# A change to a kernel

A Trainium2 kernel in raw Bass. Each change is traced through the code before it is run; then its result is given, and at the end why.

## The inputs

From the reference program:

~~~python
D_MODEL = 1024
BATCH = 1
SEQ = 256
DEPTH = 2
BLOCK = 128
EPS = 1e-6
NEG = -1e30
MLA_HEADS = 8
MLA_Q_RANK = 256
MLA_KV_RANK = 128
MLA_NOPE = 64
MLA_ROPE = 32
MLA_V = 64
MLA_WIDTH = MLA_HEADS * MLA_V
ROPE_THETA = 10000.0
SWA_HEADS = 8
SWA_KV_HEADS = 2
SWA_GROUP = SWA_HEADS // SWA_KV_HEADS
SWA_HEAD_DIM = 64
SWA_WINDOW = 128
SWA_WIDTH = SWA_HEADS * SWA_HEAD_DIM
SWA_KV_WIDTH = SWA_KV_HEADS * SWA_HEAD_DIM
DIFF_HEADS = 4
DIFF_HEAD_DIM = 64
DIFF_WIDTH = DIFF_HEADS * 2 * DIFF_HEAD_DIM
REL_BUCKETS = 32
REL_MAX_DIST = 128
REL_HEADS = SWA_HEADS + DIFF_HEADS
N_BRANCH = 3
IN_SPLITS = (MLA_Q_RANK, MLA_KV_RANK, MLA_ROPE, MLA_WIDTH,
             SWA_WIDTH, SWA_KV_WIDTH, SWA_KV_WIDTH, SWA_WIDTH,
             DIFF_WIDTH, DIFF_WIDTH, DIFF_WIDTH, DIFF_WIDTH,
             N_BRANCH * D_MODEL)
IN_COLS = sum(IN_SPLITS)
N_EVEN = (DEPTH + 1) // 2
N_ODD = DEPTH // 2
LRU_WIDTH = D_MODEL // 2
LRU_BLOCKS = 8
LRU_BLOCK = LRU_WIDTH // LRU_BLOCKS
TOP_K = 2
def setup_inputs(seed=0):
    out = dict(first_inputs(seed))
    for name, value in second_inputs(seed + 1).items():
        if name != "x":
            out[name + "_2"] = value
    return out
def setup_inputs(seed=0):
    import zlib
    import numpy as np
    out = dict(_drawn_inputs(seed))
    spreads = {}
    factors = {'g_q': 4.65,
     'sink': 8.0,
     'norm_mix_2': 2.936,
     'norm_ffn_2': 2.77,
     'norm_final_2': 8.11,
     'ev_ga_b_2': 8.0,
     'ev_gx_b_2': 8.0,
     'ev_f_b_2': 15.131,
     'od_gate_b_2': 5.156,
     'od_head_norm_2': 4.667}
    for name, (base, spread) in spreads.items():
        noise = np.random.default_rng([zlib.crc32(name.encode()), seed]).standard_normal(out[name].shape)
        drawn = base * np.exp(spread * noise) if base else spread * noise
        out[name] = __import__('jax').numpy.asarray(drawn.astype(out[name].dtype))
    for name, factor in factors.items():
        out[name] = (out[name] * factor).astype(out[name].dtype)
    return out
~~~

## The kernel

This version passes the check below. Parts that the changes do not touch are left out, as marked.

~~~python
from contextlib import ExitStack
import numpy as np
import concourse.bass as bass
from concourse import mybir
F32 = mybir.dt.float32
F32R = mybir.dt.float32r
I32 = mybir.dt.int32
U32 = mybir.dt.uint32
ALU = mybir.AluOpType
ACT = mybir.ActivationFunctionType
AX_X = mybir.AxisListType.X
P = 128
# ... lines 13 to 18 left out
def shape_constants(S):
# ... lines 20 to 44 left out
    before = (j < i)
    flip = np.eye(P)[::-1]
    iota = np.tile(np.arange(P)[None, :], (P, 1))
    out = dict(ident=np.eye(P), onehot=onehot, window=window, cos=cos, sin=sin, rot=rot, causal=causal,
               chunkmask=chunkmask, restart=restart, pick=pick, before=before,
               flip=flip, iota=iota)
# ... lines 51 to 53 left out
        self.known, self.counts = known, {}
    def tick(self, sem, *step, by=1):
        self.counts[sem.name] = self.counts.get(sem.name, 0) + by
        self.counts[(sem.name, *step)] = self.counts[sem.name]
        return by
    def when(self, sem, *step):
        return self.known.get((sem.name, *step), 1)
def two_blocks(nc, A, C, out, known):
    _, S, D = A["x"].shape
    L = A["w_in"].shape[0]
    KD, NT = D // P, S // P
    FF = A["ev_ffn_w1_2"].shape[2]
    NE, _, FE = A["od_exp_w1_2"].shape[1:]
    SLOT, RING = 2176, 6
    ticks = Ticks(known)
    tick, when = ticks.tick, ticks.when
# ... lines 70 to 80 left out
    def sem(name):
        return ctx.enter_context(nc.semaphore(name))
# ... lines 83 to 103 left out
    ident = sb("ident", P)
    mean = {n: sb(f"mean{n}", P) for n in (1024, 256, 128)}
    vecs = sb("vecs", 192)
# ... lines 107 to 113 left out
    sbias = sb("sbias", 2 * NT * S, within=dense)
    probsT = sb("probsT", 2, NT, S, within=dense)
    zeros_sb = split(sbias, 2 * NT * S)[:, 0:512]
    sbias = split(sbias, 2, NT, S)
    tmp = sb("tmp", 2, S, within=dense)
# ... lines 119 to 131 left out
    before, iota = mean[256], mean[128]
    flat = place(3 * KD * S)
    gates = split(flat, 24, S)
    table_up, lines = split(flat[:, 0:12 * 384], 12, 384), flat[:, 4608:5120]
    flip, onehot_sb, window_sb = flat[:, 5120:5248], flat[0:32, 5248:5760], None
    table = place(12, 384)
# ... lines 138 to 141 left out
    rowsA, rowsB = cq_flat[:, 0:P], cq_flat[:, P:2 * P]
# ... lines 143 to 145 left out
    qb, kb, vb = place(4, S), place(S), place(NT, P)
    xin = place(8 * S)
    qkc = split(xin, 8, S)
    xin = split(xin, NT, D)
    qc, kc = qkc[:, 0:4], qkc[:, 4:8]
# ... lines 151 to 154 left out
    ada_sum, ada_product = place(2, S), place(KD, S)
# ... lines 156 to 194 left out
    NA = rows[-1][3]
# ... lines 196 to 199 left out
    NB = rows[-1][3] - NA
    def vec(name, i, n=1):
        a = vec_at[name] + i
        return vecs[:, a:a + n]
# ... lines 204 to 208 left out
    c_act, c_t = few(8), few(8)
    modsum, mod, gain, gpost = few(24), few(24), few(8), few(8)
# ... lines 211 to 213 left out
    lamv, lamp, lame = split(few(4 * L), 4, L), few(2 * L), few(2 * L)
    nlam, gsub = few(L), few(L)
    mx, nmx, den, rden, esink, scl = (split(few(8), 4, 2) for _ in range(6))
    fb, eps = few(1), few(1)
# ... lines 218 to 223 left out
    item_expert, item_count = few(MAXI + 1), few(1)
    ssum = few(2)
# ... lines 226 to 232 stand in the diff
    psum_ready = sem("psum_ready")
    act_step, dve_step = sem("act_step"), sem("dve_step")
    x_ready, h_ready, sq_ready, rstd_ready = sem("x_ready"), sem("h_ready"), sem("sq_ready"), sem("rstd_ready")
    left_hi_ready, left_ready = sem("left_hi_ready"), sem("left_ready")
    piece_hi_ready, piece_ready = sem("piece_hi_ready"), sem("piece_ready")
    lame_ready, root_ready = sem("lame_ready"), sem("root_ready")
    vecs_ready, mod_ready, const_ready = sem("vecs_ready"), sem("mod_ready"), sem("const_ready")
    ada_ready, ada1_ready, ada1_step, modsum_ready, table_ready = \
        sem("ada_ready"), sem("ada1_ready"), sem("ada1_step"), sem("modsum_ready"), sem("table_ready")
# ... lines 242 to 258 left out
    stream = []
    where = {}
    loaded_at = []
    def item(key, src, shape=None, copies=None):
        n = len(stream)
        where[key] = n
        shape = shape or tuple(src.shape[1:])
        assert int(np.prod(shape)) <= SLOT
        at = (n % RING) * SLOT
        tile = split(ring[:, at:at + int(np.prod(shape))], *shape)
        copies = copies(tile) if copies else [(tile, src)]
        stream.append((tile, copies))
        loaded_at.append((loaded_at[n - RING] if n >= RING else 0) + 16 * len(copies))
# ... lines 272 to 283 stand in the diff
                 ("kvb", 1440, 1696), ("zb", 1696, 1952), ("zb1", 1952, 2208), ("qc", 2208, 2464),
                 ("qc1", 2464, 2720), ("kc", 2720, 2976), ("kc1", 2976, 3232), ("vc", 3232, 3488),
                 ("vc1", 3488, 3744), ("zc", 3744, 4000), ("zc1", 4000, 4256)]
        for key, a, b in edges:
# ... lines 288 to 300 left out
            if key == "za1":
# ... lines 302 to 304 left out
                    for k in range(2) for a_, b_, c_, d_ in ((0, 512, 0, HEAD), (512, 768, HEAD, HEAD + ROPE))])
                ukv = A["w_ukv"][l].rearrange("p (h d) -> p h d", d=2 * HEAD)
# ... lines 307 to 315 stand in the diff
                    item(("ada", l + 1, j), cols("w_ada", l + 1, 256 * j, 256 * j + 256))
            item(("gcols", l, i), cols("w_in", l, 4256 + 256 * i, 4512 + 256 * i))
# ... lines 318 to 324 left out
    for n, key in enumerate(EVEN_IN):
# ... lines 326 to 336 left out
    for n, key in enumerate(ODD_IN):
# ... lines 338 to 353 left out
        key, j = pieces[n]
# ... lines 355 to 358 left out
    written, freed_at = {}, {}
    def wrote(*key):
        tick(psum_ready, *key)
        return 1
    def psum(eng, *key):
        eng.wait_ge(psum_ready, when(psum_ready, *key))
        return bank[known.get(("bank", *key), 0)]
# ... lines 366 to 372 left out
    SCALE = {"a": float(HEAD + ROPE) ** -0.5, "b": HEAD ** -0.5, "c": HEAD ** -0.5, "f": HEAD ** -0.5}
# ... lines 374 to 391 left out
    def after(q):
# ... lines 393 to 405 left out
    scratch = nc.dram_tensor("scratch", (12, 512), F32, kind="Internal").ap()
    block = ctx.enter_context(nc.Block())
    @block.tensor
    def _(pe):
# ... lines 410 to 412 left out
        def claim(group, key, freed_by, *step):
            n = order[group][turn[group] % 4]
            turn[group] += 1
            if n in busy:
                pe.wait_ge(busy[n][0], busy[n][1])
            busy[n] = (freed_by, when(freed_by, *step))
            ticks.counts[("bank", *key)] = n
            return bank[n]
        def take(*key):
            n = where[key]
            pe.wait_ge(slot_loaded[n % RING], loaded_at[n])
            return stream[n][0]
        def release(*key):
            freed_at[where[key]] = (psum_ready, ticks.counts["psum_ready"])
        def chunk(key, group, freed_by, step, K, left, right, cols=S, rows=P, base=0, fresh=None):
# ... lines 428 to 434 left out
        def mean_square(key, n, scale, tile=sq, first=0):
            b = claim("gemm", ("ms", *key), rstd_ready, *key)
            for k in range(n):
                pe.wait_ge(sq_ready, when(sq_ready, *key, k))
                m = nc.tensor.matmul(b[:, 0:S], mean[scale], tile[:, first + k], start=(k == 0), stop=(k == n - 1))
            m.then_inc(psum_ready, wrote("ms", *key))
        def project(slot, key, n, freed_by, src=h, K=KD, first=0, fresh=None):
# ... lines 442 to 444 left out
        def project_tokens(slot, key, width, freed_by, src=h, K=KD, a=0):
# ... lines 446 to 450 left out
            m.then_inc(psum_ready, wrote(*key))
        def product(b, left, right, first, last):
# ... lines 453 to 461 left out
        def project_piece(item_key, j, key, freed_by, fresh=None):
# ... lines 463 to 468 left out
            m.then_inc(psum_ready, wrote(*key))
            release_piece(item_key, j)
        def project_tokens_pieces(item_key, key, freed_by):
# ... lines 472 to 476 left out
            for t in range(NT):
                for k in range(KD):
                    m = product(b[:, t * 256:t * 256 + 256],
                                [a[:, k, t * P:t * P + P] for a in (left_hi, left_lo)], [a[:, :, k] for a in w],
                                k == 0, k == KD - 1)
# ... lines 482 to 512 stand in the diff
            .then_inc(psum_ready, wrote("lines"))
        pe.wait_ge(consts_set, when(consts_set, "ones"))
        pe.wait_ge(const_ready, when(const_ready, "lamp"))
        b = claim("gemm", ("lams",), lame_ready, "lame")
        nc.tensor.matmul(b[:, 0:2 * L], ones_sb[0:HEAD, 0:P], lamp[0:HEAD, :], start=True, stop=True)\
            .then_inc(psum_ready, wrote("lams"))
        def scores(u):
# ... lines 520 to 527 left out
            elif br == "c":
                pe.wait_ge(proj_ready, when(proj_ready, "kc", l, i // 2))
            else:
                pe.wait_ge(proj_ready, when(proj_ready, "kf", 3))
                pe.wait_ge(clog_ready, when(clog_ready, "all"))
# ... lines 533 to 551 left out
        def turn_probs(u):
# ... lines 553 to 559 left out
            m.then_inc(psum_ready, wrote("t", br, l, i))
        def values(u):
# ... lines 562 to 579 left out
            m.then_inc(psum_ready, wrote("o", br, l, i))
        def run_units(us, between, ahead=0):
            for u in us[:ahead]:
                scores(u)
            for n in range(len(us) + 2):
# ... lines 585 to 589 left out
                    turn_probs(us[n - 1])
                if n > 1 and us[n - 2][3]:
# ... lines 592 to 598 stand in the diff
                    m = nc.tensor.matmul(b[:, 2 * a + j:2 * a + j + 1], sums[:, a, P * j:P * j + P], ones_sb[:, 0:1],
                                         start=True, stop=True)
# ... lines 601 to 618 stand in the diff
            w = take("ckv", l)
            project(w, ("ckv", l), 1, proj_ready)
            chunk(("kr", l), "gemm", proj_ready, ("kr", l), KD, lambda k: w[:, k, P:2 * P], lambda k: h[:, k])
            release("ckv", l)
            for j in range(2):
                key = "za" + "1" * j
                w = take(key, l)
                project(w, ("za", l), 2, z_ready, first=2 * j)
                release(key, l)
# ... lines 628 to 634 stand in the diff
                chunk(("qn", l, m_), "gemm", proj_ready, ("qn", l, m_), 2,
                      lambda k: w[:, k, P * m_:P * m_ + P], lambda k: cq[:, k])
# ... lines 637 to 648 left out
            for t in range(NT):
                b = claim("gemm", ("va", l, t), proj_ready, "va", l, t)
                nc.tensor.matmul(b, cq[:, 2, P * t:P * t + P], w[:, 1], start=True, stop=True)\
                    .then_inc(psum_ready, wrote("va", l, t))
            release("ukv", l)
            for i in range(2):
                key = "qb" + "1" * i
                w = take(key, l)
                project(w, ("qb", l), 2, proj_ready, first=2 * i)
                release(key, l)
            w = take("kvb", l)
            project(w, ("kb", l), 1, proj_ready)
            project_tokens(w, ("vb", l), P, proj_ready, a=P)
            release("kvb", l)
            for name in ("zb", "qc", "kc", "vc", "zc"):
                for j in range(2):
                    w = take(name + "1" * j, l)
                    if name == "vc":
                        project_tokens(w, ("vc", l, j), 256, proj_ready)
# ... lines 668 to 674 stand in the diff
                    slot[0] = take("gcols", l, n // 2)
                chunk(("gcols", l, n), "gemm", tanh_ready, ("gcols", l, n), KD,
# ... lines 677 to 685 left out
            for i in range(4):
                b = claim("gemm", ("ms", "sub", l, i), rstd_ready, "sub", l, i)
                pe.wait_ge(sq_ready, when(sq_ready, "sub", l, i, 0))
                nc.tensor.matmul(b[:, 0:S], mean[128], subsq[:, i], start=True, stop=True)\
                    .then_inc(psum_ready, wrote("ms", "sub", l, i))
# ... lines 691 to 839 left out
        for name, src, ready in (("h", h, None), ("x", x, None)):
# ... lines 841 to 866 left out
        def scatter():
            for r, n in enumerate(SC):
                t, half = divmod(r, 2)
# ... lines 870 to 881 left out
        m.then_inc(item_products, tick(item_products, by=max(span(item_products), 1)))
        ticks.counts[("item_products", "begin")] = ticks.counts["item_products"]
        count = pe.value_load(item_count[0:1, 0:1].bitcast(I32), min_val=NE, max_val=MAXI)
        with pe.Fori(0, count) as i:
# ... lines 886 to 901 left out
            def down(blk):
                pe.wait_ge(item_vector, at(item_vector, i, "hT", blk))
                for half in range(2):
# ... lines 905 to 912 left out
                    m.then_inc(item_products, tick(item_products, "half", q))
# ... lines 914 to 946 left out
    def _(act):
        def fetch(s, dst, src, **how):
            act.dma_start(dst, src, **how).then_inc(s, tick(s, by=16))
        for dst, ap, n, end in rows:
# ... lines 951 to 956 stand in the diff
        for n, name in enumerate(("lam_q1", "lam_k1", "lam_q2", "lam_k2")):
            fetch(loaded_bias, lamv[0:HEAD, n], A[name].rearrange("l d -> d l"),
# ... lines 959 to 962 left out
        fetch(loaded_tables, iota8, C["iota"][:, 0:8])
        fetch(loaded_tables, flip, C["flip"])
# ... lines 965 to 988 stand in the diff
                nc.scalar.activation(sq[:, k], src[:, k], ACT.Square).then_inc(sq_ready, tick(sq_ready, *key, k))
                behind(k)
        def piece_upper(n):
# ... lines 992 to 994 left out
            act.wait_ge(slot_loaded[i % RING], loaded_at[i])
# ... lines 996 to 1000 left out
        def left_upper(key, k, src, *ready):
            act.wait_ge(*ready)
            nc.scalar.activation(left_hi[:, k], src, ACT.Copy).then_inc(left_hi_ready, tick(left_hi_ready, *key, k))
# ... lines 1004 to 1007 left out
        def copy_out(key, dst, n=S):
            b = psum(act, *key)
            nc.scalar.activation(dst, b[0:dst.shape[0], 0:n], ACT.Copy).then_inc(proj_ready, tick(proj_ready, *key))
        def half_tanh(key, dst):
            b = psum(act, *key)
            nc.scalar.activation(dst, b[:, 0:S], ACT.Tanh, scale=0.5).then_inc(tanh_ready, tick(tanh_ready, *key))
        def exps(u):
# ... lines 1015 to 1018 left out
            for t in range(NT):
                s = src[:, S * t:S * t + S] if br == "a" else sbias[:, n % 2, t]
                m = nc.scalar.activation(probs[:, n % 4, t], s, ACT.Exp, bias=nmx[:, n % 4, t:t + 1],
                                         scale=SCALE["a"] if br == "a" else 1.0, accum_out=den[:, n % 4, t:t + 1])
# ... lines 1023 to 1052 left out
        def gate_share(l, n):
            half_tanh(("gcols", l, n), gates[:, n])
            if n in ADA_UNIT and l + 1 < L:
                modulation(l + 1, ADA_UNIT[n])
# ... lines 1057 to 1071 stand in the diff
                nc.scalar.activation(sq[:, c], b[:, 0:S], ACT.Square).then_inc(sq_ready, tick(sq_ready, *name))
                copy_out(key, cq[:, c])
            copy_out(("kr", l), krope)
            for c in range(4):
# ... lines 1076 to 1081 stand in the diff
                copy_out(("qr", l, c), qr[:, c])
            for c in range(4):
                copy_out(("kn", l, c), kn[:, c])
            for t in range(NT):
                copy_out(("va", l, t), va[:, t], n=512)
            for c in range(4):
                copy_out(("qb", l, c), qb[:, c])
            copy_out(("kb", l, 0), kb)
            copy_out(("vb", l), vb.rearrange("p a b -> p (a b)"))
            for c in range(4):
# ... lines 1092 to 1107 stand in the diff
            for c in range(4):
                root("sub", l, c, slot=c)
# ... lines 1110 to 1132 left out
        for i, (name, dst) in enumerate((("xr", conv[:, :, 3:3 + S]), ("yr", yr), ("qf", qf), ("kf", kf))):
# ... lines 1134 to 1136 left out
            if name == "xr":
# ... lines 1138 to 1141 left out
                nc.scalar.activation(lru_p, lru_p, ACT.Exp, scale=-1.0).then_inc(lru_act, tick(lru_act, "lam"))
# ... lines 1143 to 1164 left out
        nc.scalar.activation(ug, ug, ACT.Sqrt, scale=-1.0).then_inc(lru_act, tick(lru_act, "root"))
# ... lines 1166 to 1213 left out
        nc.scalar.activation(kintra, kintra, ACT.Exp, scale=-1.0).then_inc(gla_act, tick(gla_act, "exp"))
        act.wait_ge(gla_dve, when(gla_dve, "one"))
        nc.scalar.activation(kintra, kintra, ACT.Ln).then_inc(gla_act, tick(gla_act, "ln"))
        for hd in range(4):
# ... lines 1218 to 1222 left out
            for n in range(CHUNKS):
                nc.scalar.activation(kstate[:, hd, 64 * n:64 * n + 64], glog[:, hd, 64 * n:64 * n + 64], ACT.Exp,
                                     scale=-1.0, bias=glog[:, hd, 64 * n + 63:64 * n + 64])\
# ... lines 1226 to 1262 left out
        m.then_inc(item_scalar, tick(item_scalar, by=max(span(item_scalar), 1)))
# ... lines 1264 to 1271 left out
        with act.Fori(0, count) as i:
            for q, (w, blk, half) in enumerate(halves):
# ... lines 1274 to 1280 left out
                for step, n in after(q):
                    if step == "hid":
                        act.wait_ge(item_products, at(item_products, i, "half", nth[3, n, 1]))
# ... lines 1284 to 1293 left out
                    elif step == "xe":
                        for g in range(2):
                            act.wait_ge(item_products, at(item_products, i, "gather", g))
                            nc.scalar.activation(xe_hi[:, 4 * g:4 * g + 4].rearrange("p a b -> p (a b)"), bank[GB[g]],
                                                 ACT.Copy).then_inc(item_scalar, tick(item_scalar, "xe", g))
# ... lines 1299 to 1305 left out
        nc.scalar.activation(ssum, ssum, ACT.Sqrt, scale=1.0 / D, bias=eps).then_inc(last_scalar, tick(last_scalar, "root"))
    @block.vector
    def _(dve):
        V = nc.vector
        def link(m):
            m.then_inc(dve_step, tick(dve_step))
            dve.wait_ge(dve_step, ticks.counts["dve_step"])
        def bank_of(*key):
            return bank[known.get(("bank", *key), 0)]
        V.memset(ones_sb, 1.0).then_inc(consts_set, tick(consts_set, "ones"))
# ... lines 1316 to 1326 stand in the diff
        dve.wait_ge(vecs_ready, when(vecs_ready, "all"))
        link(V.scalar_tensor_tensor(c_act, c_t, 1.0, vec("c", 0, 8), ALU.add, ALU.mult))
        V.tensor_scalar(c_act, c_act, 0.5, None, ALU.mult).then_inc(vecs_ready, tick(vecs_ready, "c_act"))
# ... lines 1330 to 1336 stand in the diff
                dve.wait_ge(slot_loaded[n % RING], loaded_at[n])
                ws.append(stream[n][0])
            for k in range(KD):
                for a in range(2):
                    if k == 0:
                        m = V.tensor_scalar(sums[:, a], ws[a][:, k], c_act[:, k:k + 1], None, ALU.mult)
                    else:
                        dve.wait_ge(dve_step, when(dve_step, "ada", l, i, k - 1, a))
                        m = V.scalar_tensor_tensor(sums[:, a], ws[a][:, k], c_act[:, k:k + 1], sums[:, a],
                                                   ALU.mult, ALU.add)
                    if k < KD - 1:
                        m.then_inc(dve_step, tick(dve_step, "ada", l, i, k, a))
                    else:
                        m.then_inc(ada_ready, tick(ada_ready, l, i))
            for a in range(2):
# ... lines 1352 to 1357 stand in the diff
        V.tensor_tensor(lines[0:12, :], b[0:12, :], window_sb, ALU.add)\
            .then_inc(const_ready, tick(const_ready, "lines"))
        for l in range(L):
            for j in range(2):
                V.tensor_tensor(lamp[0:HEAD, 2 * l + j:2 * l + j + 1], lamv[0:HEAD, 2 * j, l:l + 1],
                                lamv[0:HEAD, 2 * j + 1, l:l + 1], ALU.mult)\
                    .then_inc(const_ready, tick(const_ready, "lamp"))
        dve.wait_ge(lame_ready, when(lame_ready, "lame"))
        for l in range(L):
            link(V.tensor_tensor(nlam[:, l:l + 1], lame[:, 2 * l + 1:2 * l + 2], lame[:, 2 * l:2 * l + 1], ALU.subtract))
# ... lines 1368 to 1374 stand in the diff
                .then_inc(rstd_ready, tick(rstd_ready, *key))
            dve.wait_ge(rstd_ready, when(rstd_ready, *key))
            return rstd[:, slot]
# ... lines 1378 to 1434 left out
        def run_units(us):
            for n in range(len(us) + 2):
                if n < len(us):
                    stats(us[n])
                if 0 < n <= len(us):
                    normalise(us[n - 1])
# ... lines 1441 to 1461 stand in the diff
            dve.wait_ge(proj_ready, when(proj_ready, "ckv", l, 0))
            for c in range(2):
# ... lines 1464 to 1468 left out
            def rotate(key, dst, *name):
# ... lines 1470 to 1472 left out
                V.tensor_tensor(dst, dst, tmp[:, 0], ALU.add).then_inc(rope_ready, tick(rope_ready, *name))
                dve.wait_ge(rope_ready, when(rope_ready, *name))
            rotate(("rotk", l), krope, "k", l)
            for c in range(2):
                rotate(("rotq", l, c), qr[:, c], "q", l, c)
            for c in range(4):
# ... lines 1479 to 1484 stand in the diff
                dve.wait_ge(oc_ready, when(oc_ready, "sq", l, c))
                link(V.scalar_tensor_tensor(o["c"][:, c], o["c"][:, c], gsub[:, l:l + 1], r, ALU.mult, ALU.mult))
# ... lines 1487 to 1504 left out
            for c in range(KD):
                V.tensor_tensor(x[:, c], x[:, c], yo[:, c], ALU.add).then_inc(x_ready, tick(x_ready, "l", l, c))
# ... lines 1507 to 1518 left out
        def normed(key, weights, parts=False):
# ... lines 1520 to 1760 left out
        m.then_inc(item_vector, tick(item_vector, by=max(span(item_vector), 1)))
# ... lines 1762 to 1764 left out
        def add(r, sem):
            t, half = divmod(r, 2)
            a = acc[:, t, 512 * half:512 * half + 512]
            V.tensor_tensor(a, bank[(2, 3, 6, 7)[r]], a, ALU.add).then_inc(sem, tick(sem, "add", r))
# ... lines 1769 to 1812 left out
                .then_inc(last_vector, tick(last_vector, "out", t))
# ... lines 1814 to 1845 stand in the diff
            w, blk, half = halves[q]
            dst = ring_slot(q)
            if w == 2:
                src, dst = w2[e, 2 * blk + half], split(dst, 2, D)
# ... lines 1850 to 1857 stand in the diff
                sp.dma_start(tile, src).then_inc(slot_loaded[n % RING], 16)
        sp.wait_ge(psum_ready, when(psum_ready, "ms", "gla", 3))
        for q in range(ERING - 2):
            load(0, q)
        sp.wait_ge(psum_ready, when(psum_ready, "odout", KD - 1))
        for q in range(ERING - 2, ERING):
            load(0, q)
        sp.wait_ge(route_ready, when(route_ready, "items"))
# ... lines 1866 to 1868 left out
        with sp.Fori(0, count - 1) as i:
            e, following = expert(i), expert(i + 1)
            for q in range(NH):
                sp.wait_ge(item_vector, at(item_vector, i, "lo", q))
# ... lines 1873 to 1877 left out
        for q in range(NH - ERING):
            sp.wait_ge(item_vector, at(item_vector, count, "lo", q, items=-1))
            load(e, q + ERING)
        for t in range(NT):
            sp.wait_ge(last_vector, when(last_vector, "out", t))
            sp.dma_start(out[0, P * t:P * t + P, :], acc[:, t]).then_inc(stored, tick(stored, by=16))
        sp.wait_ge(stored, ticks.counts["stored"])
# ... lines 1885 to 1892 left out
def kernel(**inputs):
# ... lines 1894 to 1898 left out
    for _ in range(3):
        nc = bacc.Bacc("TRN2", target_bir_lowering=False, num_devices=1)
        A = {n: nc.dram_tensor(f"in_{n}", a.shape, mybir.dt.from_np(a.dtype), kind="ExternalInput").ap()
             for n, a in arrays.items()}
        C = {n: nc.dram_tensor(f"const_{n}", a.shape, F32, kind="ExternalInput").ap() for n, a in constants.items()}
# ... lines 1904 to 1908 left out
~~~

## The check

Each version is built for the chip and then run in the instruction-level simulator with its race detector on. The run must end, and the outputs must be finite and agree with the reference within bounds. A version can fail by a data race, a semaphore race, a deadlock, NaN or inf, wrong values, a read of memory that it has not written, or a refusal by the build. The simulator fills memory that was never written with NaN and refuses most reads of bytes that still belong to an earlier tile.

## Change 1, to the kernel above

~~~diff
--- before.py
+++ after.py
@@ -226,7 +226,7 @@
     loaded_rows, loaded_bias, loaded_tables = sem("loaded_rows"), sem("loaded_bias"), sem("loaded_tables")
     loaded_block2 = sem("loaded_block2")
     loaded_gla, loaded_moe = sem("loaded_gla"), sem("loaded_moe")
-    x_in = sem("x_in")
+    x_in, ident_in = sem("x_in"), sem("ident_in")
     lines_out, table_in = sem("lines_out"), sem("table_in")
     slot_loaded = [sem(f"slot_loaded{i}") for i in range(RING)]
     consts_set, rows_ready = sem("consts_set"), sem("rows_ready")
@@ -272,12 +272,14 @@
     def cols(name, l, a, b, k=None):
         w = A[name][l]
         return w.rearrange("(k p) n -> p k n", p=P)[:, :, a:b]
-    ADA_ORDER, ADA_VECTOR = (0, 4, 1, 5, 2, 3), 4
-    ADA_AFTER = ("za1", "qb", "zb", "qc")
+    ADA_FIRST = (0, 3, 1, 2)
+    ADA_VECTOR, ADA_POOL = (0, 1, 2), [(0, 3), (0, 4), (0, 5)] + [(l, i) for l in range(1, L) for i in range(6)]
+    ADA_AFTER = [("ckv", 0, 8), ("za1", 0, 9), ("qb", 0, 10), ("kvb", 0, 11), ("zb1", 1, 0), ("qc1", 1, 1),
+                 ("kc1", 1, 2), ("vc1", 1, 3)]
     ADA_UNIT = {1: 1, 7: 2, 13: 3, 19: 4}
     for l in range(L):
         if l == 0:
-            for i in ADA_ORDER:
+            for i in ADA_FIRST:
                 for j in (2 * i, 2 * i + 1):
                     item(("ada", l, j), cols("w_ada", l, 256 * j, 256 * j + 256))
         edges = [("cq", 0, 256), ("ckv", 256, 416), ("za", 416, 672), ("za1", 672, 928), ("qb", 928, 1440),
@@ -307,9 +309,9 @@
                 item(("ukv", l), None, (2, 512), lambda tile: [
                     (tile[:, j].rearrange("p (h d) -> p h d", h=8), ukv[:, :, HEAD * j:HEAD * j + HEAD])
                     for j in range(2)])
-            if key in ADA_AFTER and l + 1 < L:
-                j = ADA_AFTER.index(key)
-                item(("ada", l + 1, j), cols("w_ada", l + 1, 256 * j, 256 * j + 256))
+            for after, ahead, j in ADA_AFTER:
+                if after == key and l + ahead < L and (l == 0 or ahead):
+                    item(("ada", l + ahead, j), cols("w_ada", l + ahead, 256 * j, 256 * j + 256))
         for i in range(12):
             if i % 3 == 0 and l + 1 < L:
                 for j in range(4 + 2 * i // 3, 6 + 2 * i // 3):
@@ -482,31 +484,21 @@
             m.then_inc(psum_ready, wrote(*key))
             for j in range(2):
                 release_piece(item_key, j)
-        pe.wait_ge(x_in, when(x_in, "ident"))
+        pe.wait_ge(ident_in, when(ident_in, "all"))
+        pe.wait_ge(loaded_rows, when(loaded_rows, "all"))
+        b = claim("gemm", ("vecs",), vecs_ready, "all")
+        nc.tensor.transpose(b[:, 0:NA], rowsA[0:NA, :], ident[0:NA, 0:NA])
+        m = nc.tensor.transpose(b[:, NA:NA + NB], rowsB[0:NB, :], ident[0:NB, 0:NB])
+        m.then_inc(psum_ready, wrote("vecs"))
+        pe.wait_ge(x_in, when(x_in, "x"))
         for t in range(NT):
             for g in range(2):
                 b = claim("gemm", ("xT", t, g), x_ready, "in", t, g)
                 for c in range(4):
                     m = nc.tensor.transpose(b[:, P * c:P * c + P], xin[:, t, (4 * g + c) * P:(4 * g + c) * P + P], ident)
                 m.then_inc(psum_ready, wrote("xT", t, g))
-        pe.wait_ge(loaded_rows, when(loaded_rows, "all"))
-        b = claim("gemm", ("vecs",), vecs_ready, "all")
-        nc.tensor.transpose(b[:, 0:NA], rowsA[0:NA, :], ident[0:NA, 0:NA])
-        m = nc.tensor.transpose(b[:, NA:NA + NB], rowsB[0:NB, :], ident[0:NB, 0:NB])
-        m.then_inc(psum_ready, wrote("vecs"))
-        def modulation_direct(l, i):
-            b = claim("gemm", ("mod", l, i), modsum_ready, l, i)
-            for a in range(2):
-                w = take("ada", l, 2 * i + a)
-                for j in range(2):
-                    for k in range(KD):
-                        m = nc.tensor.matmul(b[:, 2 * a + j:2 * a + j + 1], w[:, k, P * j:P * j + P],
-                                             c_act[:, k:k + 1], start=(k == 0), stop=(k == KD - 1))
-            m.then_inc(psum_ready, wrote("mod", l, i))
-            for a in range(2):
-                release("ada", l, 2 * i + a)
-        pe.wait_ge(vecs_ready, when(vecs_ready, "c_act"))
-        modulation_direct(0, 4)
+        pe.wait_ge(consts_set, when(consts_set, "mean"))
+        mean_square(("pre", 0), KD, 1024)
         pe.wait_ge(loaded_bias, when(loaded_bias, "all"))
         b = claim("gemm", ("lines",), const_ready, "lines")
         nc.tensor.matmul(b[0:12, :], rel_bias_sb, onehot_sb, start=True, stop=True)\
@@ -592,7 +584,7 @@
                     values(us[n - 2])
         def modulation(l, i):
             b = claim("gemm", ("mod", l, i), modsum_ready, l, i)
-            ready, sums = (ada1_ready, ada_sum) if l else (ada_ready, tmp if i % 2 == 0 else ada_sum)
+            ready, sums = (ada1_ready, ada_sum) if (l, i) in ADA_POOL else (ada_ready, (tmp, sbias[:, 0], tmp)[i])
             pe.wait_ge(ready, when(ready, l, i))
             for a in range(2):
                 for j in range(2):
@@ -601,18 +593,10 @@
             m.then_inc(psum_ready, wrote("mod", l, i))
         for l in range(L):
             if l == 0:
-                modulation(0, 0)
-                modulation_direct(0, 5)
-                for i in (1, 2, 3):
+                for i in (0, 3, 1, 2):
                     modulation(0, i)
-            mean_square(("pre", l), KD, 1024)
-            if l == 0:
-                pe.wait_ge(table_in, when(table_in, "all"))
-                pe.wait_ge(loaded_tables, when(loaded_tables, "all"))
-                for i in range(12):
-                    b = claim("gemm", ("table", i), table_ready, "table", i)
-                    nc.tensor.matmul(b[:, 0:384], flip, table_up[:, i], start=True, stop=True)\
-                        .then_inc(psum_ready, wrote("table", i))
+            else:
+                mean_square(("pre", l), KD, 1024)
             w = take("cq", l)
             project(w, ("cq", l), 2, proj_ready, fresh=("pre", l))
             release("cq", l)
@@ -628,7 +612,14 @@
             mean_square(("q", l), 2, 256)
             mean_square(("kv", l), 1, 128, first=2)
             pe.wait_ge(proj_ready, when(proj_ready, "kr", l))
+            pe.wait_ge(loaded_tables, when(loaded_tables, "all"))
             chunk(("rotk", l), "gemm", rope_ready, ("k", l), 1, lambda k: rot, lambda k: krope)
+            if l == 0:
+                pe.wait_ge(table_in, when(table_in, "all"))
+                for i in range(12):
+                    b = claim("gemm", ("table", i), table_ready, "table", i)
+                    nc.tensor.matmul(b[:, 0:384], flip, table_up[:, i], start=True, stop=True)\
+                        .then_inc(psum_ready, wrote("table", i))
             w = take("uq", l)
             pe.wait_ge(cn_ready, when(cn_ready, "q", l, 1))
             for m_ in range(4):
@@ -668,7 +659,10 @@
                     else:
                         project(w, (name, l), 2, z_ready if name[0] == "z" else proj_ready, first=2 * j)
                     release(name + "1" * j, l)
-                if name == "qc" and l + 1 < L:
+                if name == "kc" and l == 0:
+                    modulation(0, 4)
+                    modulation(0, 5)
+                if name == "zc" and l + 1 < L:
                     modulation(l + 1, 0)
             def gate_share(n):
                 if n % 2 == 0:
@@ -951,6 +945,9 @@
             base = end - n if dst is rowsA else end - n - NA
             fetch(loaded_rows, dst[base:base + n, :], ap)
         ticks.counts[("loaded_rows", "all")] = ticks.counts["loaded_rows"]
+        act.wait_ge(consts_set, when(consts_set, "eps"))
+        act.wait_ge(vecs_ready, when(vecs_ready, "all"))
+        nc.scalar.activation(c_t, vec("c", 0, 8), ACT.Tanh, scale=0.5).then_inc(act_step, tick(act_step, "c"))
         fetch(loaded_bias, rel_bias_sb, A["rel_bias"])
         fetch(loaded_bias, onehot_sb, C["onehot"])
         fetch(loaded_bias, window_sb, C["window"])
@@ -965,24 +962,12 @@
         for dst, name in ((rot, "rot"), (cos, "cos"), (sin, "sin")):
             fetch(loaded_tables, dst, C[name])
         ticks.counts[("loaded_tables", "all")] = ticks.counts["loaded_tables"]
-        act.wait_ge(consts_set, when(consts_set, "eps"))
-        act.wait_ge(vecs_ready, when(vecs_ready, "all"))
-        nc.scalar.activation(c_t, vec("c", 0, 8), ACT.Tanh, scale=0.5).then_inc(act_step, tick(act_step, "c"))
         def modulation(l, i):
             b = psum(act, "mod", l, i)
             if l > 0:
                 act.wait_ge(mod_ready, when(mod_ready, "mod", l - 1))
             nc.scalar.activation(modsum[:, 4 * i:4 * i + 4], b[:, 0:4], ACT.Copy)\
                 .then_inc(modsum_ready, tick(modsum_ready, l, i))
-        modulation(0, 4)
-        act.wait_ge(const_ready, when(const_ready, "lines"))
-        act.dma_start(scratch, lines[0:12, :]).then_inc(lines_out, tick(lines_out, "all", by=16))
-        b = psum(act, "lams")
-        nc.scalar.activation(lame, b[:, 0:2 * L], ACT.Exp).then_inc(lame_ready, tick(lame_ready, "lame"))
-        act.wait_ge(lines_out, when(lines_out, "all"))
-        shifted = bass.AP(tensor=scratch.tensor, offset=0, ap=[[1, P], [512, 12], [1, 384]])
-        act.dma_start(table_up, shifted).then_inc(table_in, tick(table_in, "all", by=16))
-        act.wait_ge(loaded_tables, when(loaded_tables, "all"))
         def squares(key, n, src, ready, behind=lambda k: None):
             for k in range(n):
                 act.wait_ge(*ready(k))
@@ -1057,15 +1042,19 @@
         for l in range(L):
             squares(("pre", l), KD, x, lambda k: (x_ready, when(x_ready, "in", NT - 1, 1) if l == 0 else
                                                   when(x_ready, "l", l - 1, k)))
-            if l == 0:
-                for i in (0, 5, 1, 2, 3):
-                    modulation(l, i)
             root("pre", l)
             if l == 0:
-                for i in range(12):
-                    b = psum(act, "table", i)
-                    nc.scalar.activation(table[:, i], b[:, 0:384], ACT.Copy)\
-                        .then_inc(table_ready, tick(table_ready, "table", i))
+                modulation(0, 0)
+                act.wait_ge(const_ready, when(const_ready, "lines"))
+                act.dma_start(scratch, lines[0:12, :]).then_inc(lines_out, tick(lines_out, "all", by=16))
+                b = psum(act, "lams")
+                nc.scalar.activation(lame, b[:, 0:2 * L], ACT.Exp).then_inc(lame_ready, tick(lame_ready, "lame"))
+                modulation(0, 3)
+                modulation(0, 1)
+                act.wait_ge(lines_out, when(lines_out, "all"))
+                shifted = bass.AP(tensor=scratch.tensor, offset=0, ap=[[1, P], [512, 12], [1, 384]])
+                act.dma_start(table_up, shifted).then_inc(table_in, tick(table_in, "all", by=16))
+                modulation(0, 2)
             for c, key in enumerate((("cq", l, 0), ("cq", l, 1), ("ckv", l, 0))):
                 b = psum(act, *key)
                 name = ("q", l, c) if c < 2 else ("kv", l, 0)
@@ -1076,6 +1065,11 @@
                 half_tanh(("za", l, c), z["a"][:, c])
             root("q", l, slot=1)
             root("kv", l, slot=2)
+            if l == 0:
+                for i in range(12):
+                    b = psum(act, "table", i)
+                    nc.scalar.activation(table[:, i], b[:, 0:384], ACT.Copy)\
+                        .then_inc(table_ready, tick(table_ready, "table", i))
             for c in range(4):
                 copy_out(("qn", l, c), qn[:, c])
             for c in range(2):
@@ -1092,16 +1086,19 @@
                 half_tanh(("zb", l, c), z["b"][:, c])
             for c in range(4):
                 copy_out(("qc", l, c), qc[:, c])
-            if l + 1 < L:
-                modulation(l + 1, 0)
             for c in range(4):
                 copy_out(("kc", l, c), kc[:, c])
+            if l == 0:
+                modulation(0, 4)
+                modulation(0, 5)
             for j in range(2):
                 b = psum(act, "vc", l, j)
                 nc.scalar.activation(vc[:, :, 256 * j:256 * j + 256], b.rearrange("p (t n) -> p t n", t=NT), ACT.Copy)\
                     .then_inc(proj_ready, tick(proj_ready, "vc", l, j))
             for c in range(4):
                 half_tanh(("zc", l, c), z["c"][:, c])
+            if l + 1 < L:
+                modulation(l + 1, 0)
             run_units(units(l), lambda n: gate_share(l, n))
             if l + 1 < L:
                 modulation(l + 1, 5)
@@ -1316,11 +1313,6 @@
         V.memset(eps, EPS).then_inc(consts_set, tick(consts_set, "eps"))
         for n in mean:
             V.memset(mean[n], 1.0 / n).then_inc(consts_set, tick(consts_set, "mean"))
-        for t in range(NT):
-            for g in range(2):
-                b = psum(dve, "xT", t, g)
-                V.tensor_copy(x[:, 4 * g:4 * g + 4, P * t:P * t + P], b.rearrange("p (c n) -> p c n", n=P))\
-                    .then_inc(x_ready, tick(x_ready, "in", t, g))
         b = psum(dve, "vecs")
         V.tensor_copy(vecs[:, 0:NA + NB], b[:, 0:NA + NB]).then_inc(vecs_ready, tick(vecs_ready, "all"))
         dve.wait_ge(act_step, when(act_step, "c"))
@@ -1330,7 +1322,7 @@
         def modulation(l, i):
             if i > 1:
                 dve.wait_ge(psum_ready, when(psum_ready, "mod", l, i - 2))
-            sums = tmp if i % 2 == 0 else ada_sum
+            sums = (tmp, sbias[:, 0], tmp)[i]
             ws = []
             for a in range(2):
                 n = where["ada", l, 2 * i + a]
@@ -1352,6 +1344,11 @@
                 freed_at[where["ada", l, 2 * i + a]] = (ada_ready, ticks.counts["ada_ready"])
         dve.wait_ge(vecs_ready, when(vecs_ready, "c_act"))
         modulation(0, 0)
+        for t in range(NT):
+            for g in range(2):
+                b = psum(dve, "xT", t, g)
+                V.tensor_copy(x[:, 4 * g:4 * g + 4, P * t:P * t + P], b.rearrange("p (c n) -> p c n", n=P))\
+                    .then_inc(x_ready, tick(x_ready, "in", t, g))
         modulation(0, 1)
         b = psum(dve, "lines")
         dve.wait_ge(loaded_bias, when(loaded_bias, "all"))
@@ -1368,7 +1365,6 @@
             V.tensor_scalar(nlam[:, l:l + 1], nlam[:, l:l + 1], -lam_init(l), None, ALU.add)
             V.tensor_scalar(gsub[:, l:l + 1], vec("g_sub", l), 1.0 - lam_init(l), None, ALU.mult)\
                 .then_inc(dve_step, tick(dve_step, "lam"))
-        dve.wait_ge(loaded_tables, when(loaded_tables, "all"))
         def inverse_root(*key, slot=0):
             dve.wait_ge(root_ready, when(root_ready, *key))
             V.reciprocal(rstd[:, slot], rstd[:, slot])\
@@ -1441,21 +1437,37 @@
                 if n > 1 and us[n - 2][3]:
                     output(us[n - 2])
         for l in range(L):
+            def gate_gain():
+                dve.wait_ge(modsum_ready, when(modsum_ready, l, 5))
+                V.tensor_tensor(mod[:, 16:24], modsum[:, 16:24], vec("b_ada", 24 * l + 16, 8), ALU.add)\
+                    .then_inc(mod_ready, tick(mod_ready, "mod", l))
+                dve.wait_ge(mod_ready, when(mod_ready, "mod", l))
+                V.tensor_tensor(gpost, mod[:, 16:24], vec("g_post", 8 * l, 8), ALU.mult)
+            def shift_gain():
+                dve.wait_ge(modsum_ready, when(modsum_ready, l, 2 if l == 0 else 3))
+                link(V.tensor_tensor(mod[:, 0:16], modsum[:, 0:16], vec("b_ada", 24 * l, 16), ALU.add))
+                link(V.scalar_tensor_tensor(gain, mod[:, 8:16], 1.0, vec("g_pre", 8 * l, 8), ALU.add, ALU.mult))
             if l == 0:
-                for i in range(2, ADA_VECTOR):
-                    modulation(l, i)
-            dve.wait_ge(modsum_ready, when(modsum_ready, l, ADA_ORDER[-1] if l == 0 else 5))
-            V.tensor_tensor(mod, modsum, vec("b_ada", 24 * l, 24), ALU.add).then_inc(mod_ready, tick(mod_ready, "mod", l))
-            dve.wait_ge(mod_ready, when(mod_ready, "mod", l))
-            V.tensor_tensor(gpost, mod[:, 16:24], vec("g_post", 8 * l, 8), ALU.mult)
-            link(V.scalar_tensor_tensor(gain, mod[:, 8:16], 1.0, vec("g_pre", 8 * l, 8), ALU.add, ALU.mult))
-            r = inverse_root("pre", l)
-            for k in range(KD):
-                m = V.scalar_tensor_tensor(h[:, k], x[:, k], gain[:, k:k + 1], r, ALU.mult, ALU.mult)
-            link(m)
-            for k in range(KD):
-                V.tensor_scalar(h[:, k], h[:, k], mod[:, k:k + 1], None, ALU.add)\
-                    .then_inc(h_ready, tick(h_ready, "pre", l, k))
+                r = inverse_root("pre", l)
+                for k in range(KD):
+                    m = V.tensor_tensor(h[:, k], x[:, k], r, ALU.mult)
+                modulation(l, 2)
+                link(m)
+                shift_gain()
+                for k in range(KD):
+                    V.tensor_scalar(h[:, k], h[:, k], gain[:, k:k + 1], mod[:, k:k + 1], ALU.mult, ALU.add)\
+                        .then_inc(h_ready, tick(h_ready, "pre", l, k))
+                dve.wait_ge(loaded_tables, when(loaded_tables, "all"))
+            else:
+                shift_gain()
+                gate_gain()
+                r = inverse_root("pre", l)
+                for k in range(KD):
+                    m = V.scalar_tensor_tensor(h[:, k], x[:, k], gain[:, k:k + 1], r, ALU.mult, ALU.mult)
+                link(m)
+                for k in range(KD):
+                    V.tensor_scalar(h[:, k], h[:, k], mod[:, k:k + 1], None, ALU.add)\
+                        .then_inc(h_ready, tick(h_ready, "pre", l, k))
             for c in range(4):
                 gate("za", z["a"][:, c], l, c)
             r = inverse_root("q", l, slot=1)
@@ -1479,6 +1491,8 @@
                 gate("zb", z["b"][:, c], l, c)
             for c in range(4):
                 gate("zc", z["c"][:, c], l, c)
+            if l == 0:
+                gate_gain()
             run_units(units(l))
             for c in range(4):
                 r = inverse_root("sub", l, c, slot=c)
@@ -1814,32 +1828,29 @@
     @block.gpsimd
     def _(pool_engine):
         pool_engine.wait_ge(vecs_ready, when(vecs_ready, "c_act"))
-        pool_engine.wait_ge(psum_ready, when(psum_ready, "mod", 0, ADA_VECTOR - 1))
         G = nc.gpsimd
-        for l in range(1, L):
-            for i in range(6):
-                if i > 0:
-                    pool_engine.wait_ge(psum_ready, when(psum_ready, "mod", l, i - 1))
-                for a in range(2):
-                    n = where["ada", l, 2 * i + a]
-                    pool_engine.wait_ge(slot_loaded[n % RING], loaded_at[n])
-                    w = stream[n][0]
-                    if "ada1_ready" in ticks.counts:
-                        pool_engine.wait_ge(ada1_ready, ticks.counts["ada1_ready"])
-                    G.tensor_tensor(ada_product, w, c_act.unsqueeze(2).broadcast_to([P, KD, 256]), ALU.mult)\
-                        .then_inc(ada1_step, tick(ada1_step, "product", l, i, a))
-                    freed_at[n] = (ada1_step, ticks.counts["ada1_step"])
-                    for half in (4, 2):
-                        pool_engine.wait_ge(ada1_step, ticks.counts["ada1_step"])
-                        G.tensor_tensor(ada_product[:, 0:half], ada_product[:, 0:half], ada_product[:, half:2 * half],
-                                        ALU.add).then_inc(ada1_step, tick(ada1_step))
+        for n_, (l, i) in enumerate(ADA_POOL):
+            if n_ > 0:
+                pool_engine.wait_ge(psum_ready, when(psum_ready, "mod", *ADA_POOL[n_ - 1]))
+            for a in range(2):
+                n = where["ada", l, 2 * i + a]
+                pool_engine.wait_ge(slot_loaded[n % RING], loaded_at[n])
+                w = stream[n][0]
+                if "ada1_ready" in ticks.counts:
+                    pool_engine.wait_ge(ada1_ready, ticks.counts["ada1_ready"])
+                G.tensor_tensor(ada_product, w, c_act.unsqueeze(2).broadcast_to([P, KD, 256]), ALU.mult)\
+                    .then_inc(ada1_step, tick(ada1_step, "product", l, i, a))
+                freed_at[n] = (ada1_step, ticks.counts["ada1_step"])
+                for half in (4, 2):
                     pool_engine.wait_ge(ada1_step, ticks.counts["ada1_step"])
-                    G.tensor_tensor(ada_sum[:, a], ada_product[:, 0], ada_product[:, 1], ALU.add)\
-                        .then_inc(ada1_ready, tick(ada1_ready, l, i))
+                    G.tensor_tensor(ada_product[:, 0:half], ada_product[:, 0:half], ada_product[:, half:2 * half],
+                                    ALU.add).then_inc(ada1_step, tick(ada1_step))
+                pool_engine.wait_ge(ada1_step, ticks.counts["ada1_step"])
+                G.tensor_tensor(ada_sum[:, a], ada_product[:, 0], ada_product[:, 1], ALU.add)\
+                    .then_inc(ada1_ready, tick(ada1_ready, l, i))
     @block.sync
     def _(sp):
-        sp.dma_start(xin, A["x"][0].rearrange("(t p) d -> p t d", p=P)).then_inc(x_in, tick(x_in, "x", by=16))
-        sp.dma_start(ident, C["ident"]).then_inc(x_in, tick(x_in, "ident", by=16))
+        sp.dma_start(ident, C["ident"]).then_inc(ident_in, tick(ident_in, "all", by=16))
         w13 = {w: A[f"od_exp_w{w}_2"].rearrange("l e (a k p) f -> (l e) a p k f", a=2, p=P) for w in (1, 3)}
         w2 = A["od_exp_w2_2"].rearrange("l e (a k p) n -> (l e) a p k n", k=2, p=P)
         def load(e, q):
@@ -1850,8 +1861,9 @@
             else:
                 src, dst = w13[w][e, half][:, :, BLK * blk:BLK * blk + BLK], split(dst, 4, BLK)
             sp.dma_start(dst, src).then_inc(expert_loaded[q % ERING], 16)
-        sp.wait_ge(loaded_rows, when(loaded_rows, "all"))
         for n, (_, copies) in enumerate(stream):
+            if n == 4:
+                sp.dma_start(xin, A["x"][0].rearrange("(t p) d -> p t d", p=P)).then_inc(x_in, tick(x_in, "x", by=16))
             if n >= RING:
                 sp.wait_ge(*freed_at[n - RING])
             for tile, src in copies:
~~~

### Trace

1. The hunks in order.
 - Semaphores: `ident_in` is added.
 - Stream: level 0 streams `ADA_FIRST = (0, 3, 1, 2)`. Pieces 8 to 11 of level 0 follow ckv, za1, qb and kvb. Pieces 0 to 3 of level 1 follow zb1, qc1, kc1 and vc1.
 - PE prologue: vecs comes before the x transposes, `modulation_direct` goes, and `mean_square(("pre", 0))` moves up.
 - PE `modulation`: sums come from `tmp`, `sbias[:, 0]` or `ada_sum`. Order is 0, 3, 1, 2, with 4 and 5 after kc. The table matmuls move behind rotk, and `modulation(l + 1, 0)` moves behind zc.
 - ACT: c_t, the lines store, lame, the table DMAs, the table copies and the modulation copies move.
 - DVE: the x copies follow `modulation(0, 0)`. `mod` is split into `shift_gain` and `gate_gain`, and level 0 h is normed in two passes.
 - Pool: one loop over `ADA_POOL`, starting at (0, 3).
 - SP: ident comes first, x before item 4, and the rows wait goes.

2. Names. `for after, ahead, j in ADA_AFTER` binds `after`, and later `def after(q)` rebinds it before the blocks are traced. The closures see the function, so nothing is damaged.

3. Coverage of the ada pieces. Level 0: `ADA_FIRST` gives 0, 1, 6, 7, 2, 3, 4, 5, and the zero-ahead entries give 8 to 11. Level 1: 0 to 3 from `ADA_AFTER`, and `range(4 + 2 * i // 3, 6 + 2 * i // 3)` for i = 0, 3, 6, 9 gives 4 to 11. Every key exists once, because `(l == 0 or ahead)` drops the zero-ahead entries at level 1.

4. PE prologue. The transposes of rows need ident and rows: `ident_in` and `loaded_rows` are both waited for. The x transposes wait for `x_in`. Does moving x behind item 3 create a cycle? Items 0 to 5 need no free slot, so x is issued at once. DVE `modulation(0, 0)` needs items 0 and 1 only, then copies x. ACT squares follow `x_ready`, and PE's mean square follows those. This part moves.

5. Gemm banks in order: vecs, xT four times, ms pre, lines, lams, mod 0, mod 3, mod 1, mod 2. mod 3 reuses the bank of ms pre, freed by `rstd_ready`. DVE reaches that reciprocal after lines and `lame_ready`. ACT writes lame after its copy of mod 0, whose matmul precedes mod 3 on PE. No cycle arises here.

6. Buffers of the early sums. DVE uses `(tmp, sbias[:, 0], tmp)[i]`; `sbias[:, 0]` is [128, 2, 256], so `sums[:, a]` fits. The second use of `tmp` waits for `psum_ready` of ("mod", 0, 0), which is PE's completion. Pool alone now writes `ada_sum`. `zeros_sb` covers the same 512 columns as `sbias[:, 0]`; its writer and readers are in lines left out.

7. `shift_gain` at level 0 waits for `modsum_ready` of (0, 2). ACT copies 0, 3, 1, 2, so columns 0:16 are complete. `gate_gain` waits for (0, 5), and ACT copies 4 and then 5. ACT's (1, 0) copy waits for `mod_ready`, ticked in `gate_gain` before DVE's units. The zc gates it stands behind are fed by ACT earlier, so these orders are consistent.

8. The ring, `RING, SLOT` giving six slots. SP waits for `freed_at[n - RING]` in stream order. Items 0 to 7 are ada 0, 1, 6, 7, 2, 3, 4, 5. Item 8 is cq, waiting for item 2, freed by Pool's (0, 3) product. Item 9 is ckv. Item 10 is ada 8, waiting for item 4, freed by DVE's (0, 1). za and za1 are 11 and 12, waiting for 5 and 6. uq and ukv come under za1, then ada 9. These frees come from instructions that can run: apart from its loads and its own steps, Pool (0, 4) waits only for PE's mod(0, 3).

9. A later trip. After ada 10 (call its index q) the stream holds kvb q+1, ada 11 q+2, zb q+3, zb1 q+4, ada(1, 0) q+5, qc q+6. Any qb1 item placed after ada 10 would only push qc further out. So does the item at q+6, qc or one before it, find its slot free? It waits for `freed_at[q]`, the product of ("ada", 0, 10). That product is Pool's (0, 5), a = 0.

10. What Pool needs for it. At `n_ = 2` the loop runs `pool_engine.wait_ge(psum_ready, when(psum_ready, "mod", *ADA_POOL[n_ - 1]))`, with `ADA_POOL[1]` = (0, 4). The wait stands before either product of (0, 5), so slot q stays held until PE has finished mod(0, 4).

11. Where PE issues mod(0, 4). The level 0 list is only `for i in (0, 3, 1, 2)`. The sole other place is `if name == "kc" and l == 0: modulation(0, 4)`, inside the loop over ("zb", "qc", "kc", "vc", "zc"). PE must therefore first pass `take("qc", l)` and `take("qc1", l)`, and then both kc items. `take` waits for `slot_loaded[n % RING]` to reach `loaded_at[n]`.

12. The circle: PE waits for the qc load; SP waits for Pool's product of (0, 5); Pool waits for PE's mod(0, 4), behind qc. Could a smaller stream avoid it? With one level ada(1, 0) vanishes and qc1 sits at q+6, still before kc. Could another increment satisfy Pool? `psum_ready` counts PE completions in trace order, so the threshold lies beyond those of qc and kc. The earlier kernel did not have this link, since 4 and 5 ran directly on PE before cq.

13. Remaining places. Tables: ACT copies them after roots q and kv, which PE has fed before the table matmuls, and `table_in` is issued by ACT before those roots. The moved `loaded_tables` waits precede rotk on PE and the rotations on DVE. The two-pass h has `link(m)` behind the last product, and `modulation(0, 2)` lies between.

14. Weighing. The `zeros_sb` overlap rests on unseen lines and is only possible. The three-engine circle holds on every schedule and rests on printed lines. The forecast is that the run stops with PE at qc in level 0, SP at the slot of ada piece 10 and Pool before (0, 5).

Verdict before the run: it deadlocks (chance of passing: 4 in 100).

### Result

The version failed with a data race.

~~~text
RaceCondition: Single-core race (core 0)
READ(tmp) without proper synchronization with prior op WRITE(tmp) which is DVE instruction #65, but this READ is only synchronized with DVE instructions through #64.
Prior Instruction I-9163 : DVE TensorScalarPtr wait:S[slot_loaded1]>=32 out=[dt.float32@tmp_set:[[512, 128], [1, 256]]] in=[dt.float32@ring_set:[[13056, 128], [1, 256]], dt.float32@small_set:[[512, 128], [1, 1]]] op0=AluOpType.mult reverse0=False op1=AluOpType.bypass reverse1=False apply_transpose=False is_tensor_scalar_addr=False is_scalar_tensor_tensor=False is_tensor_tensor_scan=False negate_second_output=False  update:S[dve_step]++1
Current Instruction I-9166 : DVE TensorScalarPtr wait:S[dve_step]>=34 out=[dt.float32@tmp_set:[[512, 128], [1, 256]]] in=[dt.float32@ring_set+256:[[13056, 128], [1, 256]], dt.float32@small_set+1:[[512, 128], [1, 1]], dt.float32@tmp_set:[[512, 128], [1, 256]]] op0=AluOpType.mult reverse0=False op1=AluOpType.add reverse1=False apply_transpose=False is_tensor_scalar_addr=False is_scalar_tensor_tensor=True is_tensor_tensor_scan=False negate_second_output=False  update:S[dve_step]++1
~~~

## Trying a fix

The message names DVE's modulation(0, 2): I-9163, instruction #65, writes tmp after slot_loaded1>=32 (item 7), and I-9166 reads it behind dve_step>=34, which proves completion only through #64. The tick of #65 is 34, but the level 0 norm calls `modulation(l, 2)` before `link(m)`. That call attaches an increment to m, the last h product, which runs before #65, while its tick is counted afterwards. So m alone brings 34, and #65 brings 35. The added `modulation(l, 2)` line between m and its link sets it off. m must be counted where it stands and waited for after the modulation, which keeps the interleaving. The other printed links follow their instruction directly. Hidden behind this, steps 9 to 12 hold: mod(0, 4) must precede `take("qc", l)`, so 4 and 5 go behind zb, on ACT as well.

~~~diff
--- before.py
+++ after.py
@@ -660,5 +660,5 @@
                         project(w, (name, l), 2, z_ready if name[0] == "z" else proj_ready, first=2 * j)
                     release(name + "1" * j, l)
-                if name == "kc" and l == 0:
+                if name == "zb" and l == 0:
                     modulation(0, 4)
                     modulation(0, 5)
@@ -1085,11 +1085,11 @@
             for c in range(4):
                 half_tanh(("zb", l, c), z["b"][:, c])
+            if l == 0:
+                modulation(0, 4)
+                modulation(0, 5)
             for c in range(4):
                 copy_out(("qc", l, c), qc[:, c])
             for c in range(4):
                 copy_out(("kc", l, c), kc[:, c])
-            if l == 0:
-                modulation(0, 4)
-                modulation(0, 5)
             for j in range(2):
                 b = psum(act, "vc", l, j)
@@ -1452,6 +1452,7 @@
                 for k in range(KD):
                     m = V.tensor_tensor(h[:, k], x[:, k], r, ALU.mult)
+                m.then_inc(dve_step, tick(dve_step, "normed", l))
                 modulation(l, 2)
-                link(m)
+                dve.wait_ge(dve_step, when(dve_step, "normed", l))
                 shift_gain()
                 for k in range(KD):
~~~

Ticks now follow execution order, so each accumulation waits for its own predecessor. PE needs only items through zb1 before mod(0, 4); Pool then frees ada 10 for qc. Piece (1, 2) is followed by five items through zc1 before its slot recurs, so mod(1, 0) is reachable. ACT copies 4 and 5 before qc, matching bank order. The remaining risks are the zeros_sb overlap and left-out stream lines; success is likelier than not. Chance of passing: 80 in 100.

The patched version passed the check.

The run confirms that the patched version finishes and passes (it was not run on a chip). The patch cures the numbering fault and keeps `modulation(0, 2)` between the product and its wait. It gives up the change's place for `modulation(0, 4)` and `modulation(0, 5)`, behind kc. That move came in the same patch, so no run shows that it was needed; only the printed lines do. The `zeros_sb` overlap raised no error.

## Why change 1 failed

The deciding rule comes from the code: `tick` counts in the order in which the builder's lines run, so where a wait in between goes by that count, an increment has to be numbered where its instruction stands. Before the change `link(m)` directly followed the products, behind every early modulation, so both orders agreed.

For a chip, the Trainium skill's VectorE page says the DRAIN does not make a same-engine read-after-write safe, yet measured one intervening DVE op as removing the stale read. The k = 0, a = 1 instruction intervenes here, so harm is unclear (not run).

The trace in hindsight. Step 13 went wrong. It noted that the two-pass h has "`link(m)` behind the last product, and `modulation(0, 2)` lies between" and closed there. The printed `link` calls `tick(dve_step)` at the call, and `modulation` ticks and waits on the same semaphore. Adding up the ticks before it would have shown the exchange: 1 for `c_act`, 14 for each of two modulations and 4 in the `nlam` loop, together 33. The verdict of a deadlock therefore named the wrong failure: the race stops the run first.

The patched version does not have the circle of steps 9 to 12: PE issues `modulation(0, 4)` after zb and before `take("qc", l)`, so Pool can free ada piece 10 before qc is needed. The moved ACT copies keep the same order, which matters because PE's later claims of those banks wait for `modsum_ready`.

To carry over. When an instruction's increment is attached after other code has ticked the same semaphore, compare execution order with numbering order and recount the waits in between.
